# A change to a kernel

A Trainium2 kernel in raw Bass. Each change is traced through the code before it is run; then its result is given, and at the end why.

## The inputs

From the reference program:

~~~python
D_MODEL = 1024
BATCH = 1
SEQ = 256
DEPTH = 2
DEC_BATCH = 8
DEC_SEQ = 16
PAST_LEN = 512
CHUNK = 64
N_MIXERS = 2
N_GLA = (DEPTH + 1) // 2
N_SGU = DEPTH // 2
GLA_HEADS = 4
GLA_KEY = D_MODEL // 2
GLA_VAL = D_MODEL
GLA_DK = GLA_KEY // GLA_HEADS
GLA_DV = GLA_VAL // GLA_HEADS
GLA_GATE_RANK = 16
GLA_TAU = 16.0
GLA_IN = 2 * GLA_KEY + 2 * GLA_VAL + GLA_GATE_RANK
SGU_CHUNK = 128
SGU_GROUPS = 4
SGU_HALF = 3 * D_MODEL
SGU_GROUP_DIM = SGU_HALF // SGU_GROUPS
D_FF = 4 * D_MODEL
NORM_EPS = 1e-6
LN_EPS = 1e-5
kernel_name = "gla_sgu_macaron_stream_step"
_drawn_inputs = setup_inputs
def setup_inputs(seed: int = 0) -> dict:
    key = jax.random.key(seed)
    ks = jax.random.split(key, 24)
    D = D_MODEL
    def nrm(k, shape, scale):
        return jax.random.normal(k, shape, jnp.float32) * scale
    return {
        "x_prompt": nrm(ks[0], (BATCH, SEQ, D), 1.0),
        "x_sample": nrm(ks[1], (DEC_BATCH, DEC_SEQ, D), 1.0),
        "state_gla": nrm(ks[2], (N_GLA, DEC_BATCH, GLA_HEADS, GLA_DK, GLA_DV), 1.0),
        "norm_pre": 1.0 + nrm(ks[3], (DEPTH, 3, D), 0.05),
        "norm_post": 1.0 + nrm(ks[4], (DEPTH, 3, D), 0.05),
        "ffn_w_gate": nrm(ks[5], (DEPTH, 2, D, D_FF), D ** -0.5),
        "ffn_w_up": nrm(ks[6], (DEPTH, 2, D, D_FF), D ** -0.5),
        "ffn_w_down": nrm(ks[7], (DEPTH, 2, D_FF, D), D_FF ** -0.5),
        "gla_w_in": nrm(ks[8], (N_GLA, D, GLA_IN), D ** -0.5),
        "gla_w_gate2": nrm(ks[9], (N_GLA, GLA_GATE_RANK, GLA_KEY), GLA_GATE_RANK ** -0.5),
        "gla_b_gate": nrm(ks[10], (N_GLA, GLA_KEY), 0.1),
        "gla_norm": 1.0 + nrm(ks[11], (N_GLA, GLA_DV), 0.05),
        "gla_w_out": nrm(ks[12], (N_GLA, GLA_VAL, D), GLA_VAL ** -0.5),
        "sgu_w_in": nrm(ks[13], (N_SGU, D, 2 * SGU_HALF), D ** -0.5),
        "sgu_b_in": nrm(ks[14], (N_SGU, 2 * SGU_HALF), 0.02),
        "sgu_ln_g": 1.0 + nrm(ks[15], (N_SGU, SGU_HALF), 0.05),
        "sgu_ln_b": nrm(ks[16], (N_SGU, SGU_HALF), 0.02),
        "sgu_w_s": nrm(ks[17], (N_SGU, SGU_GROUPS, SGU_CHUNK, SGU_CHUNK), SGU_CHUNK ** -0.5),
        "sgu_b_s": 1.0 + nrm(ks[18], (N_SGU, SGU_GROUPS, SGU_CHUNK), 0.05),
        "sgu_w_out": nrm(ks[19], (N_SGU, SGU_HALF, D), SGU_HALF ** -0.5),
    }
def setup_inputs(seed=0):
    import zlib
    import numpy as np
    out = dict(_drawn_inputs(seed))
    spreads = {}
    factors = {'sgu_ln_b': 2.861, 'sgu_b_s': 2.933}
    for name, (base, spread) in spreads.items():
        noise = np.random.default_rng([zlib.crc32(name.encode()), seed]).standard_normal(out[name].shape)
        drawn = base * np.exp(spread * noise) if base else spread * noise
        out[name] = jnp.asarray(drawn.astype(out[name].dtype))
    for name, factor in factors.items():
        out[name] = (out[name] * factor).astype(out[name].dtype)
    return out
~~~

## The kernel

This version passes the check below. Parts that the changes do not touch are left out, as marked.

~~~python
from contextlib import ExitStack
import concourse.bass as bass
from concourse import mybir
F32 = mybir.dt.float32
F32R = mybir.dt.float32r
U32 = mybir.dt.uint32
ALU = mybir.AluOpType
ACT = mybir.ActivationFunctionType
P = 128
WIDE = 256
KT = 8
BANK = 512
RMS_EPS = 1e-6
def build_trunk(nc, a, outs, plan):
    seq, D = a["x_prompt"].shape[1:]
    dec_batch, dec_seq = a["x_sample"].shape[:2]
    NP = seq // P
    NT = NP + 1
    TOK = NT * P
    DK = D // P
    FF = a["ffn_w_gate"].shape[-1]
    FK = FF // P
    assert dec_batch * dec_seq == P and DK == KT and TOK <= BANK
    FFN_CHUNKS = 2 * FF // WIDE + FF // (P * KT) * (D // WIDE)
    DOWN_STEPS = FK // KT
    QUARTERS = D // WIDE
    HEADS, DH, DV = a["state_gla"].shape[2:]
    VT = DV // P
    RANK = a["gla_w_gate2"].shape[1]
    GLA_TAU = 16.0
    GCH = 64
    assert DH == P and DV == WIDE and HEADS * DV == D and dec_seq <= GCH
    Q_CHUNKS = HEADS * DH // WIDE
    V_TILE = 4 * Q_CHUNKS
    R_TILE = V_TILE + HEADS * NT
    R_AT = 2 * Q_CHUNKS + HEADS
    OUT_AT = R_AT + HEADS
    DEC_BANKS = (3, 7, 2, 3)
    GLA_CHUNKS = OUT_AT + QUARTERS
    HALF = a["sgu_ln_g"].shape[1]
    SPATIAL = a["sgu_w_s"].shape[1]
    LN_EPS = 1e-5
    V_CHUNKS = HALF // WIDE
    SGU_STEPS = HALF // (P * KT)
    SGU_CHUNKS = 2 * V_CHUNKS + SGU_STEPS * QUARTERS
    U_TILE = NT * V_CHUNKS
    SGU_OUT_TILE = U_TILE + HALF // P
    PER_SET = KT * P // WIDE
# ... lines 49 to 58 left out
    CHUNKS = chunk0[-1]
    xp = a["x_prompt"].rearrange("b (t p) d -> p (b t) d", p=P)
    xs = a["x_sample"].rearrange("b l d -> (b l) d")
    yp = outs["y_prompt"].rearrange("b (t p) d -> p (b t) d", p=P)
    ys = outs["y_sample"].rearrange("b l d -> (b l) d")
    with ExitStack() as ctx:
        def sb(name, shape, dt=F32):
            return ctx.enter_context(nc.sbuf_tensor(name + "_sb", shape, dt))
        def shared(*wanted):
            with ExitStack() as scope:
                return [scope.enter_context(nc.sbuf_tensor(name + "_sb", shape, dt))
                        for name, shape, dt in wanted]
        def sem(name):
            return ctx.enter_context(nc.semaphore(name))
# ... lines 73 to 82 left out
        xhi = sb("xhi", [P, DK, TOK], F32R)
        xlo = sb("xlo", [P, DK, TOK], F32R)
        yg = sb("yg", [P, DK, TOK])
        raw = sb("raw", [P, 2, KT, WIDE])
        whi = sb("whi", [P, 2, KT, WIDE], F32R)
        wlo = sb("wlo", [P, 2, KT, WIDE], F32R)
# ... lines 89 to 122 left out
            ("ln_var", [P, NT], F32), ("ln_rstd", [P, NT], F32))
        _, ulo1, ulo2, w_rows = shared(("under_uhi0", [P, KT, TOK], F32), ("ulo1", [P, KT, TOK], F32R),
                                       ("ulo2", [P, KT, TOK], F32R), ("w_rows", [P, 2, SPATIAL, P], F32))
        v_set, uhi, ulo = [v0, v1, v2], [uhi0, uhi1, uhi2], [ulo0, ulo1, ulo2]
        assert SGU_STEPS == len(v_set)
        next_hi, _, next_lo = shared(
            ("next_hi", [P, KT, WIDE], F32R), ("next_between", [P, FK * TOK - KT * WIDE], F32),
            ("next_lo", [P, KT, WIDE], F32R))
        weights = [(whi[:, 0], wlo[:, 0]), (whi[:, 1], wlo[:, 1]), (next_hi, next_lo)]
        NEXT = 2
        y_rows, = shared(("y_rows", [P, NT, D], F32))
        x_rows = yg[:, :, :].rearrange("p k t -> p (k t)").rearrange("p (n d) -> p n d", n=NT)
        banks = [ctx.enter_context(nc.psum_tensor(f"bank{i}", [P, BANK], F32)) for i in range(8)]
        proj = banks[:4]
        NPROJ = len(proj)
        stat = banks[4]
        const_in = sem("const_in")
        x_in = sem("x_in")
        landed = [sem(f"landed{i}") for i in range(2)]
        w_hi = sem("w_hi")
        w_lo = sem("w_lo")
        w_used = sem("w_used")
        y_first = sem("y_first")
        tile_out = sem("tile_out")
        consts_ready = sem("consts_ready")
        xt_ready = sem("xt_ready")
        x_new = sem("x_new")
        x_hi = sem("x_hi")
        x_lo = sem("x_lo")
        x_sq = sem("x_sq")
        x_acc = sem("x_acc")
        x_acc_pool = sem("x_acc_pool")
        y_sq = sem("y_sq")
# ... lines 156 to 232 left out
        def v_at(i, t):
            at = i % PER_SET * WIDE
            return v_set[i // PER_SET][:, t, at:at + WIDE]
        def gain(g, b, k):
            kind, layer, which = plan[b]
            return g[:, bass.ds((layer * 3 + which) * DK + k, 1)]
        def pairs_of_groups(eng, group, unroll):
            if unroll:
                for q in range(QUARTERS):
                    group(q, q % 2)
                return
            with eng.Fori(0, QUARTERS // 2) as it:
                for parity in range(2):
                    group(2 * it + parity, parity)
        @block.sync
        def _(sp):
            sp.dma_start(x_rows[:, 0:NP, :], xp).then_inc(x_in, 16)
            sp.dma_start(x_rows[:, NP, :], xs).then_inc(x_in, 16)
            sp.dma_start(ident_tri[:, :, :], a["ident_tri"]).then_inc(const_in, 16)
            sp.dma_start(pair_mask[:, :], a["pair_mask"]).then_inc(const_in, 16)
            sp.dma_start(g_pre[:, :], a["gain_pre"]).then_inc(const_in, 16)
            sp.dma_start(g_post[:, :], a["gain_post"]).then_inc(const_in, 16)
            sp.dma_start(g_head[:, :], a["gain_head"]).then_inc(const_in, 16)
            sp.dma_start(u_bias[:, :], a["u_bias"]).then_inc(const_in, 16)
            def load(n, src, slot, first=False):
                if not first:
                    sp.wait_ge(w_lo, n - 1)
                sp.dma_start(raw[:, slot], src).then_inc(landed[slot], 16)
            def by_k(w):
                return w.rearrange("(k p) c -> p k c", p=P)
            for b, (kind, layer, which) in enumerate(plan):
                n0 = chunk0[b]
                if kind == "ffn":
                    i = which // 2
                    gate, up = by_k(a["ffn_w_gate"][layer, i]), by_k(a["ffn_w_up"][layer, i])
                    down = by_k(a["ffn_w_down"][layer, i])
                    load(n0, gate[:, :, 0:WIDE], 0, b == 0)
                    load(n0 + 1, up[:, :, 0:WIDE], 1, b == 0)
                    with sp.Fori(1, FF // WIDE) as it:
                        load(n0 + 2 * it, gate[:, :, bass.ds(it * WIDE, WIDE)], 0)
                        load(n0 + 2 * it + 1, up[:, :, bass.ds(it * WIDE, WIDE)], 1)
                    with sp.Fori(0, QUARTERS) as q:
                        for step in range(DOWN_STEPS):
                            load(n0 + 2 * FF // WIDE + DOWN_STEPS * q + step,
                                 down[:, KT * step:KT * step + KT, bass.ds(q * WIDE, WIDE)], step % 2)
                if kind == "gla":
                    w_in, w_out = by_k(a["gla_w_in"][layer // 2]), by_k(a["gla_w_out"][layer // 2])
                    with sp.Fori(0, OUT_AT // 2) as it:
                        for slot in range(2):
                            load(n0 + 2 * it + slot, w_in[:, :, bass.ds((2 * it + slot) * WIDE, WIDE)], slot)
                    with sp.Fori(0, QUARTERS // 2) as it:
                        for slot in range(2):
                            load(n0 + OUT_AT + 2 * it + slot, w_out[:, :, bass.ds((2 * it + slot) * WIDE, WIDE)], slot)
                if kind == "sgu":
                    w_in, w_out = by_k(a["sgu_w_in"][layer // 2]), by_k(a["sgu_w_out"][layer // 2])
                    for at, start in ((0, HALF), (V_CHUNKS, 0)):
                        with sp.Fori(0, V_CHUNKS // 2) as it:
                            for slot in range(2):
                                load(n0 + at + 2 * it + slot,
                                     w_in[:, :, bass.ds((2 * it + slot) * WIDE + start, WIDE)], slot)
                    with sp.Fori(0, QUARTERS // 2) as it:
                        for c in range(2 * SGU_STEPS):
                            q, step = 2 * it + c // SGU_STEPS, c % SGU_STEPS
                            load(n0 + 2 * V_CHUNKS + 2 * SGU_STEPS * it + c,
                                 w_out[:, KT * step:KT * step + KT, bass.ds(q * WIDE, WIDE)], c % 2)
            for half in range(2):
                for t in range(NT):
                    g = half * NT + t
                    sp.wait_ge(yt_out, g + 1)
                    dst = (yp[:, t, :] if t < NP else ys)[:, half * BANK:(half + 1) * BANK]
                    sp.dma_start(dst, y_rows[:, t, half * BANK:(half + 1) * BANK]).then_inc(stored, 16)
            sp.wait_ge(stored, 16 * 2 * NT)
        @block.scalar
        def _(act):
            def round_chunk(n, slot, first=False):
                act.wait_ge(landed[slot], 8 * (n - slot) + 16)
                if not first:
                    act.wait_ge(w_used, n - 1)
                act.activation(whi[:, slot], raw[:, slot], ACT.Copy).then_inc(w_hi, 1)
            def round_next(n):
                act.wait_ge(landed[1], 8 * (n - 1) + 16)
                act.activation(next_hi[:, :, :], raw[:, 1], ACT.Copy).then_inc(w_hi, 1)
            def hi_x(b, k):
                act.wait_ge(x_new, DK * b + k + 1)
                act.activation(xhi[:, k, :], x[:, k, :], ACT.Copy, scale=gain(g_pre, b, k)).then_inc(x_hi, 1)
            def square_x(k):
                act.activation(yg[:, k, :], x[:, k, :], ACT.Square).then_inc(x_sq, 1)
            def pre_factor(b):
                act.wait_ge(factor_ready, stat0[b] + 1)
                act.activation(r_pre[:, :], stat[:, 0:TOK], ACT.Copy).then_inc(pre_read, 1)
            def output(b, n1, steps, started=False):
                def group(q, parity):
                    for step in range(steps):
                        n = n1 + q * steps + step
                        if n + 1 >= CHUNKS or started and n == n1:
                            continue
                        round_chunk(n + 1, (steps * parity + step + 1) % 2)
                        if n + 1 == chunk0[b + 1]:
                            round_next(n + 2)
                    for j in range(2):
                        m = 2 * q + j
                        if j == 0:
                            act.wait_ge(y_first, QUARTERS * b + q + 1)
                        else:
                            act.wait_ge(w_used, n1 + (q + 1) * steps)
                        act.wait_ge(y_acc, DK * b + max(m, 1))
                        psum = proj[2 * parity + j][:, 0:TOK]
                        act.activation(sq[:, j, :], psum, ACT.Square).then_inc(y_sq, 1)
                        act.activation(yg[:, bass.ds(m, 1), :], psum, ACT.Copy,
                                       scale=gain(g_post, b, m)).then_inc(tile_out, 1)
                for q in range(QUARTERS):
                    group(q, q % 2)
                act.wait_ge(factor_ready, stat0[b + 1])
                act.wait_ge(y_scaled, 2 * b + 1)
                act.activation(acc[:, :], stat[:, 0:TOK], ACT.Copy).then_inc(post_read, 1)
            act.wait_ge(const_in, 96)
            hi_x(0, 0)
            hi_x(0, 1)
            round_chunk(0, 0, True)
            for k in range(2, DK):
                hi_x(0, k)
            round_next(1)
            act.wait_ge(xt_ready, DK)
            for k in range(DK):
                square_x(k)
            for b, (kind, layer, which) in enumerate(plan):
                n0 = chunk0[b]
                if b > 0:
                    for k in range(DK):
                        hi_x(b, k)
                        square_x(k)
                if kind == "ffn":
                    f0 = ff0[b]
                    def silu(it):
                        for j in range(2):
                            act.wait_ge(tile_out, tile0[b] + 4 * it + j + 1)
                            act.activation(h_gate[:, j, :], h_gate[:, j, :], ACT.Silu).then_inc(silu_ready, 1)
                    def round_h(it):
                        for j in range(2):
                            act.wait_ge(prod_ready, f0 + 2 * it + j + 1)
                            act.activation(hhi[:, bass.ds(2 * it + j, 1), :], h_up[:, j:j + 1, :], ACT.Copy)\
                               .then_inc(h_hi, 1)
                    round_chunk(n0 + 2, 0)
                    pre_factor(b)
                    silu(0)
                    with act.Fori(1, FF // WIDE) as it:
                        round_chunk(n0 + 2 * it + 1, 1)
                        round_h(it - 1)
                        round_chunk(n0 + 2 * it + 2, 0)
                        silu(it)
                    round_h(FF // WIDE - 1)
                    output(b, n0 + 2 * FF // WIDE, DOWN_STEPS)
                if kind == "gla":
                    def tile_cols(buf, t):
                        return buf[:, :, t * P:(t + 1) * P]
                    act.wait_ge(gla_in, 48)
                    act.activation(wz_hi[:, :, :], wz[:, :, :], ACT.Copy).then_inc(wz_split, 1)
                    round_chunk(n0 + 2, 0)
                    pre_factor(b)
                    act.wait_ge(z_mm, 2)
                    act.wait_ge(z_turned, 1)
                    act.activation(z_cols[0:RANK, :], banks[6][0:RANK, 0:TOK], ACT.Copy).then_inc(z_turned, 1)
                    round_chunk(n0 + 3, 1)
                    act.wait_ge(z_mm, 3)
                    for t in range(NT):
                        act.activation(log_g_rows[:, t, :], banks[5 + t][:, :], ACT.Abs).then_inc(g_abs, 1)
                    round_chunk(n0 + 4, 0)
                    for t in range(NT):
# ... lines 401 to 419 left out
                    def round_o(h):
                        for i in range(VT):
                            act.wait_ge(o_gated, VT * h + i + 1)
                            act.activation(ohi[:, VT * h + i, :], ot[:, i, :], ACT.Copy).then_inc(o_hi, 1)
                    for h in range(HEADS):
                        act.wait_ge(k_turned, h + 1)
                        act.activation(k_rows[:, :], banks[3][:, 0:TOK], ACT.Copy).then_inc(k_out, 1)
                        round_chunk(n0 + R_AT + h + 1, (h + 1) % 2)
                        if h > 0:
# ... lines 429 to 433 left out
                        for i in range(VT):
                            act.activation(sq[:, i, :], banks[5 + i][:, 0:TOK], ACT.Square).then_inc(o_sq, 1)
                        for i in range(VT):
                            act.activation(ot[:, i, :], banks[5 + i][:, 0:TOK], ACT.Copy,
# ... lines 438 to 446 left out
                    def v_gelu(i):
                        for t in range(NT):
                            act.wait_ge(tile_out, tile0[b] + NT * i + t + 1)
                            act.activation(v_at(i, t), v_at(i, t), ACT.Gelu).then_inc(v_act, 1)
                    def round_u(i):
                        for j in range(2):
                            c = 2 * i + j
                            act.wait_ge(u_prod, c + 1)
                            act.activation(uhi[c // KT][:, c % KT, :], u_tile[:, j, :], ACT.Copy).then_inc(u_hi, 1)
# ... lines 456 to 479 left out
        def _(dve):
            def split_chunk(n, slot):
                dve.wait_ge(w_hi, n + 1)
                dve.tensor_tensor(wlo[:, slot], raw[:, slot], whi[:, slot].bitcast(F32), ALU.subtract)\
                   .then_inc(w_lo, 1)
            def lo_x(b, k):
                dve.wait_ge(x_hi, DK * b + k + 1)
                dve.scalar_tensor_tensor(xlo[:, k, :], x[:, k, :], gain(g_pre, b, k), xhi[:, k, :].bitcast(F32),
                                         ALU.mult, ALU.subtract).then_inc(x_lo, 1)
            def split_next(n):
                dve.wait_ge(w_hi, n + 1)
                dve.tensor_tensor(next_lo[:, :, :], raw[:, 1], next_hi[:, :, :].bitcast(F32), ALU.subtract)\
                   .then_inc(w_lo, 1)
            def mean(s, features, scale=1.0):
                dve.wait_ge(sums_ready, s + 1)
                dve.tensor_scalar(mean_sq[:, :], stat[:, TOK:TOK + NT], 1 / (features * scale ** 2),
                                  RMS_EPS / scale ** 2, ALU.mult, ALU.add).then_inc(mean_ready, 1)
            def spread(s, buf):
                dve.wait_ge(rstd_ready, s + 1)
                dve.tensor_tensor(diag[:, :].rearrange("p (t f) -> p t f", t=NT),
                                  ident_tri[:, 0:1, :].to_broadcast([P, NT, P]),
                                  rstd[:, buf, :].to_broadcast([P, NT, P]), ALU.mult).then_inc(diag_ready, 1)
            def pre_acc(b):
                dve.wait_ge(x_sq, DK * (b + 1))
                dve.tensor_tensor(yg[:, 4:6, :], yg[:, 4:6, :], yg[:, 6:8, :], ALU.add).then_inc(x_acc, 1)
                dve.wait_ge(x_acc_pool, 2 * (b + 1))
                dve.wait_ge(x_acc, 3 * b + 1)
                dve.tensor_tensor(yg[:, 4:6, :], yg[:, 4:6, :], yg[:, 0:3:2, :], ALU.add).then_inc(x_acc, 1)
                dve.wait_ge(x_acc, 3 * b + 2)
                dve.tensor_tensor(yg[:, 4, :], yg[:, 4, :], yg[:, 5, :], ALU.add).then_inc(x_acc, 1)
            def output(b, n1, steps, started=False):
                if b > 0:
                    dve.wait_ge(y_scaled_pool, (DK - 2) * b)
                dve.memset(acc[:, :], 0.0).then_inc(y_acc, 1)
                for q in range(QUARTERS):
                    for step in range(steps):
                        n = n1 + q * steps + step
                        if n + 1 >= CHUNKS or started and n == n1:
                            continue
                        split_chunk(n + 1, (n + 1) % 2)
                        if n + 1 == chunk0[b + 1]:
                            split_next(n + 2)
                    for j in range(2):
                        m = 2 * q + j
                        if m == DK - 1:
                            continue
                        dve.wait_ge(y_sq, DK * b + m + 1)
                        dve.wait_ge(y_acc, DK * b + 1 + m)
                        dve.tensor_tensor(acc[:, :], acc[:, :], sq[:, j, :], ALU.add).then_inc(y_acc, 1)
            dve.memset(ones[:, :], 1.0).then_inc(consts_ready, 1)
            dve.wait_ge(const_in, 96)
            for k in range(DK):
                dve.wait_ge(xt_ready, k + 1)
                dve.tensor_copy(x[:, k, :], proj[k % NPROJ][:, 0:TOK]).then_inc(x_new, 1)
            split_chunk(0, 0)
            for k in range(DK):
                lo_x(0, k)
            split_next(1)
            for b, (kind, layer, which) in enumerate(plan):
                n0, T0, last = chunk0[b], tile0[b], b == len(plan) - 1
                if kind == "ffn":
                    f0 = ff0[b]
                    def gate(it, first):
                        dve.wait_ge(w_used, n0 + 2 * it + 1)
                        for j in range(2):
                            if not first:
                                dve.wait_ge(prod_ready, f0 + 2 * it + j - 1)
                            dve.tensor_tensor(h_gate[:, j, :], proj[j][:, 0:TOK], r_pre[:, :], ALU.mult)\
                               .then_inc(tile_out, 1)
                    def product(it, first):
                        T, f = T0 + 4 * it + 2, f0 + 2 * it
                        dve.wait_ge(w_used, n0 + 2 * it + 2)
                        for j in range(2):
                            if not first:
                                dve.wait_ge(h_lo, f + j - 1)
                            dve.tensor_tensor(h_up[:, j, :], proj[2 + j][:, 0:TOK], r_pre[:, :], ALU.mult)\
                               .then_inc(tile_out, 1)
                        for j in range(2):
# ... lines 558 to 563 left out
                    spread(stat0[b], 0)
                    split_chunk(n0 + 2, 0)
                    dve.wait_ge(pre_read, b + 1)
                    gate(0, b == 0)
                    product(0, b == 0)
                    split_chunk(n0 + 3, 1)
                    gate(1, False)
                    split_chunk(n0 + 4, 0)
                    with dve.Fori(2, FF // WIDE) as it:
                        product(it - 1, False)
# ... lines 574 to 578 left out
                if kind == "gla":
# ... lines 580 to 587 left out
                    for t in range(NT):
                        dve.tensor_scalar(z_rows[:, t, :], banks[7][:, t * RANK:(t + 1) * RANK], rstd[:, 0, t:t + 1],
                                          None, ALU.mult).then_inc(z_evac, 1)
                    split_chunk(n0 + 2, 0)
                    dve.wait_ge(pre_read, b + 1)
                    def evac_qk(i):
                        dve.wait_ge(w_used, n0 + i + 1)
                        which_qk, at = divmod(i, Q_CHUNKS)
                        for j in range(2):
                            dve.scalar_tensor_tensor(qk[:, 2 * at + j, which_qk, :], proj[2 * (i % 2) + j][:, 0:TOK],
                                                     (DH ** -0.5, 1.0)[which_qk], r_pre[:, :], ALU.mult, ALU.mult)\
                               .then_inc(tile_out, 1)
                    def evac_v(h):
                        dve.wait_ge(w_used, n0 + 2 * Q_CHUNKS + h + 1)
                        for t in range(NT):
                            dve.tensor_scalar(v_rows[:, t, h * DV:(h + 1) * DV], proj[(NT * h + t) % NPROJ][:, 0:DV],
                                              rstd[:, 0, t:t + 1], None, ALU.mult).then_inc(tile_out, 1)
                    evac_qk(0)
                    split_chunk(n0 + 3, 1)
                    evac_qk(1)
                    split_chunk(n0 + 4, 0)
                    evac_qk(2)
                    for t in range(NT):
                        dve.wait_ge(g_log, t + 1)
                        dve.scalar_tensor_tensor(log_g_rows[:, t, :], banks[5 + t][:, :], 0.0, log_g_rows[:, t, :],
                                                 ALU.min, ALU.subtract).then_inc(g_done, 1)
                    split_chunk(n0 + 5, 1)
                    evac_qk(3)
                    dve.wait_ge(z_mm, 4)
                    for t in range(NT):
                        dve.tensor_copy(b_cum[:, :, t * P:(t + 1) * P],
                                        banks[5 + t][:, :].rearrange("p (h t) -> p h t", h=HEADS))\
                           .then_inc(b_copied, 1)
                    dve.wait_ge(b_copied, NT)
                    for at, size, span in ((0, seq, GCH), (seq, P, dec_seq)):
                        cut = lambda buf: buf[:, :, at:at + size].rearrange("p h (c l) -> p h c l", l=span)
                        dve.tensor_tensor(cut(k_dec), cut(b_cum)[:, :, :, span - 1:span].to_broadcast(
                                              [P, HEADS, size // span, span]), cut(b_cum), ALU.subtract)\
                           .then_inc(b_diff, 1)
                    evac_v(0)
                    split_chunk(n0 + 6, 0)
                    evac_v(1)
                    dve.wait_ge(d_exp, 1)
                    for h in range(HEADS):
                        dve.tensor_tensor(k_dec[:, h, :], k_dec[:, h, :], qk[:, h, 1, :], ALU.mult)\
                           .then_inc(k_decayed, 1)
                    split_chunk(n0 + 7, 1)
                    evac_v(2)
                    dve.wait_ge(b_exp, 2 * NT)
                    for h in range(HEADS):
                        dve.tensor_tensor(qk[:, h, 0, :], qk[:, h, 0, :], e_pos[:, h, :], ALU.mult)
                        dve.tensor_tensor(qk[:, h, 1, :], qk[:, h, 1, :], e_neg[:, h, :], ALU.mult)\
                           .then_inc(qk_ready, 1)
                    split_chunk(n0 + 8, 0)
                    evac_v(3)
                    def gate_o(h):
                        dve.wait_ge(factor_ready, stat0[b] + 2 + h)
# ... lines 645 to 705 left out
                    def v_evac(i):
                        dve.wait_ge(rows_in[i % 2], 16 * (i // 2 + 1))
                        dve.wait_ge(w_used, n0 + i + 1)
                        for t in range(NT):
                            bank = banks[4 + t] if i == 1 and t > 0 else proj[(NT * i + t) % NPROJ]
                            dve.scalar_tensor_tensor(v_at(i, t), bank[:, 0:WIDE],
                                                     rstd[:, 0, t:t + 1], feat_rows[:, i % 2, 0, :],
                                                     ALU.mult, ALU.add).then_inc(tile_out, 1)
                    def v_stats(i):
                        for t in range(NT):
                            dve.wait_ge(v_act, NT * i + t + 1)
                            dve.bn_stats(ln_stats[:, t, i, :], v_at(i, t)).then_inc(v_stat, 1)
                    def normalise(i):
                        for t in range(NT):
                            dve.tensor_scalar(v_at(i, t), v_at(i, t), ln_mean_var[:, t, 0:1], ln_rstd[:, t:t + 1],
                                              ALU.subtract, ALU.mult).then_inc(ln_norm, 1)
                    def u_product(i):
                        for j in range(2):
                            dve.wait_ge(u_act, 2 * i + j + 1)
                            dve.wait_ge(mix_out, 4 * i + 2 * j + 2)
                            dve.tensor_tensor(u_tile[:, j, :], u_tile[:, j, :], mixed[:, j, :], ALU.mult)\
                               .then_inc(u_prod, 1)
# ... lines 728 to 781 left out
                for k in range(DK):
                    if k < 2:
                        dve.wait_ge(y_scaled, 2 * b + k + 1)
                    else:
                        dve.wait_ge(y_scaled_pool, (DK - 2) * b + k - 1)
                    dve.tensor_tensor(x[:, k, :], x[:, k, :], yg[:, k, :], ALU.add).then_inc(x_new, 1)
                    if k == 0:
                        dve.wait_ge(post_read, b + 1)
# ... lines 790 to 795 left out
        def _(pool):
            def power(s, buf):
                pool.wait_ge(mean_ready, s + 1)
                pool.tensor_tensor(rstd[:, buf, :], mean_sq[:, :], minus_half[:, :].to_broadcast([P, NT]), ALU.pow)\
                    .then_inc(rstd_ready, 1)
            def pre_acc(b):
                for k in (0, 2):
                    pool.wait_ge(x_sq, DK * b + k + 2)
                    pool.tensor_tensor(yg[:, k, :], yg[:, k, :], yg[:, k + 1, :], ALU.add).then_inc(x_acc_pool, 1)
                power(stat0[b], 0)
            pool.memset(minus_half[:, :], -0.5).then_inc(consts_ready, 1)
            pool.wait_ge(consts_ready, 2)
            for b, (kind, layer, which) in enumerate(plan):
                if kind == "gla":
                    def load_s0(h):
                        pool.dma_start(s0[:, h % 2], a["state_gla"][layer // 2, :, h].rearrange("b p v -> p b v"))\
                            .then_inc(s0_in[h % 2], 16)
                    j = layer // 2
                    pool.wait_ge(x_new, DK * b + 1)
                    with nc.allow_non_contiguous_dma(reason="16 columns of w_in"):
                        pool.dma_start(wz[:, :, :], a["gla_w_in"][j].rearrange("(k p) c -> p k c", p=P)[
# ... lines 817 to 823 left out
                if kind == "sgu":
                    j = layer // 2
                    def load_bias(i):
                        pool.dma_start(feat_rows[:, i % 2, 0, :], a["sgu_b_in"][j:j + 1, HALF + i * WIDE:
                                       HALF + (i + 1) * WIDE].to_broadcast([P, WIDE])).then_inc(rows_in[i % 2], 16)
                    pool.wait_ge(x_new, DK * b + 1)
                    load_bias(0)
                    load_bias(1)
# ... lines 832 to 864 left out
                if kind == "sgu":
                    def load_ln(i):
                        for which_row, name in enumerate(("sgu_ln_g", "sgu_ln_b")):
                            pool.dma_start(feat_rows[:, i % 2, which_row, :], a[name][j:j + 1, i * WIDE:(i + 1) * WIDE]
                                           .to_broadcast([P, WIDE])).then_inc(rows_in[i % 2], 16)
                    def affine(i):
# ... lines 871 to 882 left out
                        if i % PER_SET == PER_SET - 1:
                            at = i // PER_SET * KT * P
                            pool.dma_start(outs["sgu_v_sample"][j].rearrange("b l c -> (b l) c")[:, at:at + KT * P],
                                           v_set[i // PER_SET][:, NP, :]).then_inc(v_stored, 16)
                    for i in range(2, V_CHUNKS):
                        pool.wait_ge(tile_out, tile0[b] + NT * (i - 1))
# ... lines 889 to 917 left out
        def _(pe):
            def multiply(out, slot, k, j, rhs_hi, rhs_lo, start, stop):
                cols = slice(j * P, (j + 1) * P)
                w_hi_part, w_lo_part = weights[slot]
                pe.matmul(out, w_hi_part[:, k, cols], rhs_hi, start=start, stop=False)
                pe.matmul(out, w_hi_part[:, k, cols], rhs_lo, start=False, stop=False)
                return pe.matmul(out, w_lo_part[:, k, cols], rhs_hi, start=False, stop=stop)
            def sums(part, last=None, ready=0):
                for t in range(NT):
                    mm = pe.matmul(stat[:, TOK + t:TOK + t + 1], part[:, t * P:(t + 1) * P], ones[:, 0:1],
                                   start=t == 0, stop=last is None, skip_group_check=True)
                if last is not None:
                    pe.wait_ge(y_sq, ready)
                    for t in range(NT):
                        mm = pe.matmul(stat[:, TOK + t:TOK + t + 1], last[:, t * P:(t + 1) * P], ones[:, 0:1],
                                       start=False, stop=t == NT - 1, skip_group_check=True)
                mm.then_inc(sums_ready, 1)
            def factors(s):
                pe.wait_ge(diag_ready, s + 1)
                pe.matmul(stat[:, 0:TOK], ones[:, :], diag[:, :], start=True, stop=True).then_inc(factor_ready, 1)
            def multiply_rows(out, slot, k, t, start, stop):
                cols = slice(t * P, (t + 1) * P)
                w_hi_part, w_lo_part = weights[slot]
                pe.matmul(out, xhi[:, k, cols], w_hi_part[:, k, :], start=start, stop=False)
                pe.matmul(out, xhi[:, k, cols], w_lo_part[:, k, :], start=False, stop=False)
                return pe.matmul(out, xlo[:, k, cols], w_hi_part[:, k, :], start=False, stop=stop)
            def first_chunk(b):
                pe.wait_ge(w_lo, chunk0[b] + 1)
                if b > 0:
                    pe.wait_ge(tile_out, tile0[b])
                for k in range(KT):
                    pe.wait_ge(x_lo, DK * b + k + 1)
                    if plan[b][0] == "sgu":
                        for t in range(NT):
                            mm = multiply_rows(proj[t][:, 0:WIDE], 0, k, t, k == 0, k == KT - 1)
                        continue
                    for j in range(2):
                        mm = multiply(proj[j][:, 0:TOK], 0, k, j, xhi[:, k, :], xlo[:, k, :], k == 0, k == KT - 1)
                mm.then_inc(w_used, 1)
            def pre_sums(b):
                pe.wait_ge(x_acc, 3 * (b + 1))
                if b > 0:
                    pe.wait_ge(post_read, b)
                sums(yg[:, 4, :])
            def tile(bank, slot, j, midway=None):
                for k in range(KT):
                    if midway and k == KT // 2:
                        midway()
                    mm = multiply(proj[bank][:, 0:TOK], slot, k, j, xhi[:, k, :], xlo[:, k, :], k == 0, k == KT - 1)
                return mm
            def output(b, n1, T1, steps, rhs, in_order=False):
                def group(q, parity):
                    if in_order and q == 0:
                        pe.wait_ge(tile_out, T1)
                        pe.wait_ge(w_lo, n1 + 1)
                        for k in range(KT):
                            if k == KT // 2:
                                factors(stat0[b] + HEADS)
                            pe.wait_ge(rhs(0)[2], k + 1)
                            for j in range(2):
                                mm = multiply(proj[j][:, 0:TOK], 0, k, j, rhs(0)[0][:, k, :], rhs(0)[1][:, k, :],
                                              k == 0, k == KT - 1)
                                if k == KT - 1:
                                    mm.then_inc((y_first, w_used)[j], 1)
                        return
                    pe.wait_ge(tile_out, T1 + 2 * q - 2)
                    for step in range(steps):
                        n = n1 + q * steps + step
                        pe.wait_ge(w_lo, n + 1)
                        ready, count = rhs(step)[2:]
                        if not in_order:
                            pe.wait_ge(ready, count)
                        for j in range(2):
                            for k in range(KT):
                                hi, lo = rhs(step)[:2]
                                mm = multiply(proj[2 * parity + j][:, 0:TOK], (steps * parity + step) % 2, k, j,
                                              hi[:, k, :], lo[:, k, :], step == k == 0,
                                              step == steps - 1 and k == KT - 1)
                            if j == 0 and step == steps - 1:
                                mm.then_inc(y_first, 1)
                        mm.then_inc(w_used, 1)
                pairs_of_groups(pe, group, in_order)
                pe.wait_ge(y_acc, DK * (b + 1))
                pe.wait_ge(pre_read, b + 1)
                if kind == "gla":
                    pe.wait_ge(o_scaled, HEADS * VT)
                sums(acc, sq[:, 1, :], DK * (b + 1))
                factors(stat0[b + 1] - 1)
            pe.wait_ge(const_in, 96)
            pe.wait_ge(x_in, 32)
            pe.wait_ge(consts_ready, 2)
            for k in range(DK):
                if k >= NPROJ:
                    pe.wait_ge(x_new, k - NPROJ + 1)
                for t in range(NT):
                    last = pe.transpose(proj[k % NPROJ][:, t * P:(t + 1) * P], x_rows[:, t, k * P:(k + 1) * P],
                                        ident)
                last.then_inc(xt_ready, 1)
            for b, (kind, layer, which) in enumerate(plan):
                n0, T0 = chunk0[b], tile0[b]
                first_chunk(b)
                if kind == "ffn":
                    pe.wait_ge(w_lo, n0 + 2)
                    tile(2, NEXT, 0)
                    pre_sums(b)
                    tile(3, NEXT, 1, lambda: factors(stat0[b])).then_inc(w_used, 1)
                    with pe.Fori(1, FF // WIDE) as it:
                        for slot in range(2):
                            pe.wait_ge(w_lo, n0 + 2 * it + slot + 1)
                            pe.wait_ge(tile_out, T0 + 4 * it + 2 * slot - 2)
                            tile(2 * slot, slot, 0)
# ... lines 1029 to 1032 left out
                if kind == "gla":
                    pe.wait_ge(wz_split, 2)
                    for t in range(NT):
                        cols = slice(t * P, (t + 1) * P)
                        z = banks[7][:, t * RANK:(t + 1) * RANK]
                        for k in range(KT):
                            pe.matmul(z, xhi[:, k, cols], wz_hi[:, k, :], start=k == 0, stop=False)
                            pe.matmul(z, xhi[:, k, cols], wz_lo[:, k, :], start=False, stop=False)
                            mm = pe.matmul(z, xlo[:, k, cols], wz_hi[:, k, :], start=False, stop=k == KT - 1)
                    mm.then_inc(z_mm, 1)
                    def x_tile(i, j, midway=None):
                        return tile(2 * (i % 2 if i < 2 * Q_CHUNKS else 0) + j, i % 2, j, midway)
                    def v_chunk(h, after_first=None):
                        i = 2 * Q_CHUNKS + h
                        pe.wait_ge(w_lo, n0 + i + 1)
                        for t in range(NT):
                            T = T0 + V_TILE + NT * h + t
                            pe.wait_ge(tile_out, T - NPROJ + 1)
                            out = proj[(NT * h + t) % NPROJ][:, 0:DV]
                            for k in range(KT):
                                mm = multiply_rows(out, i % 2, k, t, k == 0, k == KT - 1)
                            if t == 0 and after_first:
                                after_first()
                        mm.then_inc(w_used, 1)
# ... lines 1057 to 1080 left out
                    def cumulate():
                        pe.wait_ge(g_done, NT)
                        for t in range(NT):
                            for h in range(HEADS):
                                mm = pe.matmul(banks[5 + t][:, h * P:(h + 1) * P],
                                               log_g_rows[:, t, h * P:(h + 1) * P], tri_tok[t], start=True, stop=True)
                        mm.then_inc(z_mm, 1)
# ... lines 1088 to 1156 left out
                if kind == "sgu":
                    def v_tile(i, parity4, t):
                        second = isinstance(i, int) and i == 1
                        if not (second and t > 0):
                            pe.wait_ge(tile_out, NT * i + (T0 + t - NPROJ + 1))
                        out = banks[4 + t] if second and t > 0 else proj[(NT * parity4 + t) % NPROJ]
                        for k in range(KT):
                            mm = multiply_rows(out[:, 0:WIDE], NEXT if second else parity4 % 2, k, t,
                                               k == 0, k == KT - 1)
                        return mm
# ... lines 1167 to 1211 left out
            for g in range(2 * NT):
                half, t = divmod(g, NT)
                pe.wait_ge(x_new, DK * len(plan) + (half + 1) * DK // 2)
                if g >= NPROJ:
                    pe.wait_ge(yt_out, g - NPROJ + 1)
                for k in range(DK // 2):
                    last = pe.transpose(proj[g % NPROJ][:, k * P:(k + 1) * P],
                                        x[:, half * DK // 2 + k, t * P:(t + 1) * P], ident)
                last.then_inc(yt_ready, 1)
def constants():
    import numpy as np
    s, t = np.arange(P)[:, None], np.arange(P)[None, :]
    upto = s <= t
    tri = np.stack([s == t, upto, upto & (s // 64 == t // 64), upto & (s // 16 == t // 16)], axis=1)
    odd = np.arange(P) // 16 % 2
    return {"ident_tri": tri.astype(np.float32), "pair_mask": np.stack([1 - odd, odd], axis=1).astype(np.float32)}
def laid_out(inputs):
    import numpy as np
    def columns(g):
        return np.ascontiguousarray(g.reshape(-1, P).T)
    return {"gain_pre": columns(inputs["norm_pre"]), "gain_post": columns(inputs["norm_post"]),
            "gain_head": columns(inputs["gla_norm"]), "u_bias": columns(inputs["sgu_b_in"])}
PLAN = [("ffn", 0, 0), ("gla", 0, 1), ("ffn", 0, 2), ("ffn", 1, 0), ("sgu", 1, 1), ("ffn", 1, 2)]
def kernel(**inputs):
# ... lines 1236 to 1241 left out
    a = {name: nc.dram_tensor(name, value.shape, mybir.dt.from_np(value.dtype), kind="ExternalInput").ap()
         for name, value in arrays.items()}
    n_gla, dec_batch, heads, dk, dv = inputs["state_gla"].shape
    n_sgu, half = inputs["sgu_ln_g"].shape
# ... lines 1246 to 1249 left out
    outs = {name: nc.dram_tensor(name, shape, F32, kind="ExternalOutput").ap() for name, shape in shapes.items()}
# ... lines 1251 to 1254 left out
~~~

## The check

Each version is built for the chip and then run in the instruction-level simulator with its race detector on. The run must end, and the outputs must be finite and agree with the reference within bounds. A version can fail by a data race, a semaphore race, a deadlock, NaN or inf, wrong values, a read of memory that it has not written, or a refusal by the build. The simulator fills memory that was never written with NaN and refuses most reads of bytes that still belong to an earlier tile.

## Change 1, to the kernel above

~~~diff
--- before.py
+++ after.py
@@ -246,9 +246,13 @@
                     group(2 * it + parity, parity)
         @block.sync
         def _(sp):
-            sp.dma_start(x_rows[:, 0:NP, :], xp).then_inc(x_in, 16)
-            sp.dma_start(x_rows[:, NP, :], xs).then_inc(x_in, 16)
+            def by_k(w):
+                return w.rearrange("(k p) c -> p k c", p=P)
+            sp.dma_start(raw[:, 0], by_k(a["ffn_w_gate"][0, 0])[:, :, 0:WIDE]).then_inc(landed[0], 16)
             sp.dma_start(ident_tri[:, :, :], a["ident_tri"]).then_inc(const_in, 16)
+            for half in (slice(0, D // 2), slice(D // 2, D)):
+                sp.dma_start(x_rows[:, 0:NP, half], xp[:, :, half]).then_inc(x_in, 16)
+                sp.dma_start(x_rows[:, NP, half], xs[:, half]).then_inc(x_in, 16)
             sp.dma_start(pair_mask[:, :], a["pair_mask"]).then_inc(const_in, 16)
             sp.dma_start(g_pre[:, :], a["gain_pre"]).then_inc(const_in, 16)
             sp.dma_start(g_post[:, :], a["gain_post"]).then_inc(const_in, 16)
@@ -258,15 +262,14 @@
                 if not first:
                     sp.wait_ge(w_lo, n - 1)
                 sp.dma_start(raw[:, slot], src).then_inc(landed[slot], 16)
-            def by_k(w):
-                return w.rearrange("(k p) c -> p k c", p=P)
             for b, (kind, layer, which) in enumerate(plan):
                 n0 = chunk0[b]
                 if kind == "ffn":
                     i = which // 2
                     gate, up = by_k(a["ffn_w_gate"][layer, i]), by_k(a["ffn_w_up"][layer, i])
                     down = by_k(a["ffn_w_down"][layer, i])
-                    load(n0, gate[:, :, 0:WIDE], 0, b == 0)
+                    if b > 0:
+                        load(n0, gate[:, :, 0:WIDE], 0)
                     load(n0 + 1, up[:, :, 0:WIDE], 1, b == 0)
                     with sp.Fori(1, FF // WIDE) as it:
                         load(n0 + 2 * it, gate[:, :, bass.ds(it * WIDE, WIDE)], 0)
@@ -345,13 +348,12 @@
                 act.wait_ge(factor_ready, stat0[b + 1])
                 act.wait_ge(y_scaled, 2 * b + 1)
                 act.activation(acc[:, :], stat[:, 0:TOK], ACT.Copy).then_inc(post_read, 1)
+            round_chunk(0, 0, True)
             act.wait_ge(const_in, 96)
-            hi_x(0, 0)
-            hi_x(0, 1)
-            round_chunk(0, 0, True)
-            for k in range(2, DK):
+            for k in range(DK):
                 hi_x(0, k)
-            round_next(1)
+                if k == 5:
+                    round_next(1)
             act.wait_ge(xt_ready, DK)
             for k in range(DK):
                 square_x(k)
@@ -527,13 +529,14 @@
                         dve.wait_ge(y_acc, DK * b + 1 + m)
                         dve.tensor_tensor(acc[:, :], acc[:, :], sq[:, j, :], ALU.add).then_inc(y_acc, 1)
             dve.memset(ones[:, :], 1.0).then_inc(consts_ready, 1)
+            split_chunk(0, 0)
             dve.wait_ge(const_in, 96)
             for k in range(DK):
                 dve.wait_ge(xt_ready, k + 1)
                 dve.tensor_copy(x[:, k, :], proj[k % NPROJ][:, 0:TOK]).then_inc(x_new, 1)
-            split_chunk(0, 0)
-            for k in range(DK):
-                lo_x(0, k)
+                if k > 0:
+                    lo_x(0, k - 1)
+            lo_x(0, DK - 1)
             split_next(1)
             for b, (kind, layer, which) in enumerate(plan):
                 n0, T0, last = chunk0[b], tile0[b], b == len(plan) - 1
@@ -613,6 +616,7 @@
                                                  ALU.min, ALU.subtract).then_inc(g_done, 1)
                     split_chunk(n0 + 5, 1)
                     evac_qk(3)
+                    evac_v(0)
                     dve.wait_ge(z_mm, 4)
                     for t in range(NT):
                         dve.tensor_copy(b_cum[:, :, t * P:(t + 1) * P],
@@ -624,7 +628,6 @@
                         dve.tensor_tensor(cut(k_dec), cut(b_cum)[:, :, :, span - 1:span].to_broadcast(
                                               [P, HEADS, size // span, span]), cut(b_cum), ALU.subtract)\
                            .then_inc(b_diff, 1)
-                    evac_v(0)
                     split_chunk(n0 + 6, 0)
                     evac_v(1)
                     dve.wait_ge(d_exp, 1)
@@ -946,13 +949,27 @@
                 if b > 0:
                     pe.wait_ge(tile_out, tile0[b])
                 for k in range(KT):
-                    pe.wait_ge(x_lo, DK * b + k + 1)
-                    if plan[b][0] == "sgu":
-                        for t in range(NT):
-                            mm = multiply_rows(proj[t][:, 0:WIDE], 0, k, t, k == 0, k == KT - 1)
-                        continue
-                    for j in range(2):
-                        mm = multiply(proj[j][:, 0:TOK], 0, k, j, xhi[:, k, :], xlo[:, k, :], k == 0, k == KT - 1)
+                    pe.wait_ge(x_hi, DK * b + k + 1)
+                    for lo_ready in (False, True):
+                        if lo_ready:
+                            pe.wait_ge(x_lo, DK * b + k + 1)
+                        for j in range(NT if plan[b][0] == "sgu" else 2):
+                            cols = slice(j * P, (j + 1) * P)
+                            if plan[b][0] == "sgu":
+                                if lo_ready:
+                                    passes = [(xlo[:, k, cols], whi[:, 0, k, :])]
+                                else:
+                                    passes = [(xhi[:, k, cols], w[:, 0, k, :]) for w in (whi, wlo)]
+                                out = proj[j][:, 0:WIDE]
+                            else:
+                                if lo_ready:
+                                    passes = [(whi[:, 0, k, cols], xlo[:, k, :])]
+                                else:
+                                    passes = [(w[:, 0, k, cols], xhi[:, k, :]) for w in (whi, wlo)]
+                                out = proj[j][:, 0:TOK]
+                            for i, (stationary, moving) in enumerate(passes):
+                                mm = pe.matmul(out, stationary, moving, start=k == 0 and not lo_ready and i == 0,
+                                               stop=k == KT - 1 and lo_ready)
                 mm.then_inc(w_used, 1)
             def pre_sums(b):
                 pe.wait_ge(x_acc, 3 * (b + 1))
@@ -1004,9 +1021,10 @@
                 sums(acc, sq[:, 1, :], DK * (b + 1))
                 factors(stat0[b + 1] - 1)
             pe.wait_ge(const_in, 96)
-            pe.wait_ge(x_in, 32)
             pe.wait_ge(consts_ready, 2)
             for k in range(DK):
+                if k % (DK // 2) == 0:
+                    pe.wait_ge(x_in, 32 * (2 * k // DK + 1))
                 if k >= NPROJ:
                     pe.wait_ge(x_new, k - NPROJ + 1)
                 for t in range(NT):
~~~

### Trace

1. The hunks in order.
   - sync: `x_rows` is loaded by four DMAs in column halves, all on `x_in` (64 in total). The first `raw[:, 0]` load moves to the front on `landed[0]`. `by_k` moves up and `load(n0, ...)` becomes conditional on `b > 0`.
   - scalar: `round_chunk(0, 0, True)` goes before the `const_in` wait, and `round_next(1)` goes after `hi_x(0, 5)`.
   - vector start: `split_chunk(0, 0)` goes before `const_in`, and `lo_x(0, k - 1)` is woven between the PSUM copies.
   - vector gla: `evac_v(0)` moves ahead of `dve.wait_ge(z_mm, 4)`.
   - tensor `first_chunk`: it waits on `x_hi`, runs two passes, then waits on `x_lo` for the third. It touches `proj[0..1]`, or `proj[0..2]` for sgu.
   - tensor start: `x_in` is waited at 32 for k=0 and at 64 for k=4.

2. Weight load. `raw[:, 0]` is loaded once for n=0 and gives `landed[0]` 16. `round_chunk(0, 0, True)` waits for 8*0+16 = 16. The next slot-0 load is n=2, which waits `w_lo` >= 1, so one slot-0 load is in flight at a time. Chunk 1 raises `landed[1]` to 16, and `round_next(1)` waits for 8*0+16 = 16. `w_hi` runs 1 (chunk 0), 2 (chunk 1), and the splits wait for 1 and 2 in that order. The new source slice equals the old `gate[:, :, 0:WIDE]` for layer 0, i=0, since PLAN[0] is ("ffn", 0, 0). The counts hold.

3. Is there a cycle at start-up? ACT rounds chunk 0, which needs only the load. DVE does its memset and then its split, which waits for `w_hi` 1. PE waits `const_in` 96 (six DMAs), `x_in` and `consts_ready` 2. DVE trip k=1 copies and then runs `lo_x(0, 0)`, which needs `x_hi` 1. ACT gives that after `x_new` 1. Trip k=7 runs `lo_x(0, 6)`, which needs `x_hi` 7. `round_next(1)` at k=5 waits only for the sync load. PE transposes k=4..7 wait `x_new` 1..4. Every wait has an earlier source, so no cycle is found.

4. `x_in`. The writers are, in issue order, prompt half 0, sample half 0, prompt half 1 and sample half 1. Each does `.then_inc(x_in, 16)`, and sync places no wait between them. The reader waits `pe.wait_ge(x_in, 32 * (2 * k // DK + 1))`, giving 32*(0+1) = 32 at k=0 and 32*(1+1) = 64 at k=4. The old wait of 32 was the total of two DMAs, so it could be met only by both. Is 32 now tied to the first two? The reader at k=0 uses `x_rows[:, t, 0:128]` for t=0,1,2, which the two half-0 DMAs write.

5. A DMA's 16 arrives as separate increments from up to 16 engines that finish independently. The Trainium skill's page "DMA: Bandwidth & Descriptors" says completion is not FIFO per issuing engine, and that with two DMAs in flight on one semaphore a wait can pass on the later one's increments before the earlier has landed. With four in flight, any mixture of the 64 increments can make 32. For instance, the half-1 transfers can supply some while an engine of half 0 is still writing. Issue on the same queue does not order them. Nothing else closes it: `const_in` 96 counts `ident_tri`, issued before the four, and others issued after them, but completion of those does not prove the halves landed either. The wait at 64 is the full total and is sound. The wait at 32 is one that different increments can meet, and the transposes behind it read `x_rows`.

6. `first_chunk(0)` against the start-up copies. Transposes for k=0 and k=4 both land in `proj[0]`, and k=1 and k=5 in `proj[1]`. DVE reads them with `dve.tensor_copy(x[:, k, :], proj[k % NPROJ][:, 0:TOK])`. The copy of k=4 is `x_new` 5 and the copy of k=5 is `x_new` 6. PE's last transpose, k=7, waited only `x_new` 4. Then `first_chunk(0)` waits `w_lo` 1, which now comes from `split_chunk(0, 0)` ahead of all the copies, and `x_hi` 1, which needs `x_new` 1. `b > 0` is false, so there is no `tile_out` wait.

7. Does anything order the k=0 matmul with `start=True` into `proj[0]` after the copy of k=4? Before the change `x_lo` 1 did, because `lo_x` and the split stood after all eight copies on DVE. Now `x_lo` 1 proves only copies 0 and 1, and the hi passes run before even that wait. So PE may write `proj[0]` while DVE still has x tile 4 to read. This is a second fault, an unordered write and read of one PSUM bank. `proj[1]` has the same gap with tile 5.

8. The rest of `first_chunk`. For one bank at k=0 the passes are whi·xhi with start, wlo·xhi, then whi·xlo. Only the first has `start`, and `stop` is set in the k=7 lo pass. Each tile has its own bank, so no other group's clear intervenes. Operands are `whi[:, 0, k, cols]` and `xhi[:, k, :]`, the same bytes as `weights[0]`. For sgu the three row tiles use `proj[0..2]`. `w_lo` is awaited before any `wlo` use. For b > 0, `tile_out` at `tile0[b]` covers the evacuated projection banks. The sums are the same three terms.

9. `evac_v(0)`. It waits `w_used` n0+5, raised at the end of `v_chunk(0)`. That chunk needs `w_lo` n0+5, given by `split_chunk(n0 + 4, 0)` earlier on DVE. For t=2 it also needs `tile_out` T0+8+2-3 = T0+7, given by the first half of `evac_qk(3)`. `cumulate` waits `g_done` NT, also earlier on DVE. The `tile_out` order (qk 8, then v) is unchanged. The PE lines that place `v_chunk(0)` are left out, but no printed wait of `v_chunk(0)` depends on the `b_cum` copies.

10. `yg` reuse. `square_x(0)` writes `yg`, the bytes of `x_rows`, behind `act.wait_ge(xt_ready, DK)`, so all the transposes are done. That is unchanged.

11. Weighing. Two faults stand. The `x_in` wait at 32 comes first in the run, before the first transpose. It is ambiguous on every schedule, because four unordered DMAs feed the semaphore. The `proj[0]` overwrite comes later, after eight transposes. If the detector were to treat one queue's DMAs as ordered, the second would surface as a data race instead. The forecast is a semaphore race on `x_in`.

Verdict before the run: it fails with a semaphore race (chance of passing: 3 in 100).

### Result

The version failed with a data race.

~~~text
PsumBankConflict: PSUM bank conflict (core 0): PE WRITE(bank0) and the earlier DVE READ(bank0) both use PSUM bank 0, partitions 0-31, and nothing orders them: the earlier instruction is DVE instruction #10 and engine PE is only synchronized with DVE instructions through #8.
Prior Instruction I-1842 : DVE TensorCopy wait:S[xt_ready]>=5 out=[dt.float32@x_sb_set+1536:[[3072, 128], [1, 384]]] in=[dt.float32@bank0_set:[[512, 128], [1, 384]]]  update:S[x_new]++1
Current Instruction I-4080 :  PE Matmult wait:S[x_hi]>=1 out=[dt.float32@bank0_set:[[512, 128], [1, 384]]] in=[dt.float32r@xhi_sb_set:[[3072, 128], [1, 384]], dt.float32r@whi_sb_set:[[4096, 128], [1, 128]]] start_tensor_calc=True stop_tensor_calc=False tile_size=(128, 128) tile_position=(0, 0) 
~~~

## Trying a fix

Step 7 found it: DVE instruction I-1842, the k=4 copy (`xt_ready` 5), still reads bank0 when PE's I-4080 starts there behind `x_hi` 1. `proj[1]`, k=5, needs `x_new` 6. Step 5's ambiguous `x_in` wait of 32 is mended too, with one semaphore per half.

~~~diff
--- before.py
+++ after.py
@@ -138,5 +138,5 @@
         stat = banks[4]
         const_in = sem("const_in")
-        x_in = sem("x_in")
+        x_in = [sem(f"x_in{i}") for i in range(2)]
         landed = [sem(f"landed{i}") for i in range(2)]
         w_hi = sem("w_hi")
@@ -251,7 +251,7 @@
             sp.dma_start(raw[:, 0], by_k(a["ffn_w_gate"][0, 0])[:, :, 0:WIDE]).then_inc(landed[0], 16)
             sp.dma_start(ident_tri[:, :, :], a["ident_tri"]).then_inc(const_in, 16)
-            for half in (slice(0, D // 2), slice(D // 2, D)):
-                sp.dma_start(x_rows[:, 0:NP, half], xp[:, :, half]).then_inc(x_in, 16)
-                sp.dma_start(x_rows[:, NP, half], xs[:, half]).then_inc(x_in, 16)
+            for i, half in enumerate((slice(0, D // 2), slice(D // 2, D))):
+                sp.dma_start(x_rows[:, 0:NP, half], xp[:, :, half]).then_inc(x_in[i], 16)
+                sp.dma_start(x_rows[:, NP, half], xs[:, half]).then_inc(x_in[i], 16)
             sp.dma_start(pair_mask[:, :], a["pair_mask"]).then_inc(const_in, 16)
             sp.dma_start(g_pre[:, :], a["gain_pre"]).then_inc(const_in, 16)
@@ -949,4 +949,6 @@
                 if b > 0:
                     pe.wait_ge(tile_out, tile0[b])
+                else:
+                    pe.wait_ge(x_new, NPROJ + 2)
                 for k in range(KT):
                     pe.wait_ge(x_hi, DK * b + k + 1)
@@ -1025,5 +1027,5 @@
             for k in range(DK):
                 if k % (DK // 2) == 0:
-                    pe.wait_ge(x_in, 32 * (2 * k // DK + 1))
+                    pe.wait_ge(x_in[2 * k // DK], 32)
                 if k >= NPROJ:
                     pe.wait_ge(x_new, k - NPROJ + 1)
~~~

`x_new` 6 proves the copies of k=4 and k=5, so both banks are free; `x_hi` 8 already covers `proj[2]` and `proj[3]`. The copies need only transposes issued earlier and ACT's work, so no cycle forms. Each half's 32 is now the full total of its semaphore. One semaphore is added. The remaining risk is the moved `evac_v(0)`, whose surrounding PE lines are left out, and any unprinted use of `x_in`. Chance of passing: 86 in 100.

The patched version passed the check.

The run confirms that no reported fault remains; it was not run on a chip. The patch cures the reported bank fault; no message asked for the `x_in` hunk, and no run tested it alone. The wait orders slightly more than is needed: `x_new` 6 follows the first four `lo_x` calls, and `proj[0]` needs only `x_new` 5, so that wait could precede `proj[0]` and 6 `proj[1]`. The forecast's "need only transposes issued earlier and ACT's work" omits `const_in` 96 and the loads.

## Why change 1 failed

The deciding rule, from the message, is that two engines may not use one bank and quadrant with nothing ordering them. Before the change `split_chunk(0, 0)` stood after all eight copies on DVE, so `w_lo` 1 also protected these lines. A chip is exposed too (not run): the Trainium skill's page on PSUM says such overlap raises `PSUM_COLLISION` and returns wrong data, and the write could replace tile 4 before it is read.

The trace in hindsight. Steps 6 and 7 reached the reported pair, bank, tile and missing wait correctly. Step 11 went wrong by ranking "The `x_in` wait at 32 comes first in the run" above it. It rested on step 5, whose "Nothing else closes it" is false, as is its claim that the DMAs counted by `const_in` 96 do not prove that the halves landed. The failing run reached the first `first_chunk(0)` matmul, behind PE's waits for 32 and 64, with no report on `x_in`. Why it was not reported is not shown.

The printed code made the bank fault the firmer one: none of PE's waits covers copy k=4 before the matmul, whereas `pe.wait_ge(const_in, 96)` stands before both waits on `x_in`.

The Trainium skill's page on DMA says that an increment lands only after every earlier write from its DMA engine, and that a 128-partition transfer uses all 16 engines. `pair_mask` has 128 partitions and is issued after the four loads on the same queue, and 96 is the full total of `const_in`. By that rule `const_in` 96 already proves that all four loads landed, so the wait for 32 did not race (no chip run tested this). `x_in` alone would not prove it, because an engine can post its half-1 increments while another is still writing half 0. The patched version does not depend on that argument: each half has its own `x_in[i]`, waited at its full 32. The counts in steps 2, 3 and 9 hold.

To carry over. When a first matmul's wait is moved earlier than the copies out of reused PSUM banks, list the last copy from each bank and check that a remaining wait covers it. Before calling a wait that several DMAs can meet a race, check whether an earlier wait on the same engine already proves that those DMAs landed.
